# A change to a kernel

A Trainium2 kernel in raw Bass. Each change is traced through the code before it is run; then its result is given, and at the end why.

## The inputs

From the reference program:

~~~python
D_MODEL = 1024
BATCH = 1
SEQ = 2048
DEPTH = 2
CONV_WIDTH = 512
CONV_K = 3
POOL_WINDOWS = (2, 4, 8, 16)
POOL_WIDTH = 512
POOL_GROUP = POOL_WIDTH // len(POOL_WINDOWS)
EVEN_SIZES = (CONV_WIDTH, CONV_WIDTH, CONV_WIDTH, CONV_WIDTH, POOL_WIDTH, POOL_WIDTH)
EVEN_IN = sum(EVEN_SIZES)
EVEN_OUT = CONV_WIDTH + POOL_WIDTH
ATT_HEADS = 8
ATT_KV_HEADS = 2
ATT_HEAD_DIM = 64
ATT_WIDTH = ATT_HEADS * ATT_HEAD_DIM
ATT_KV_WIDTH = ATT_KV_HEADS * ATT_HEAD_DIM
WINDOW = 128
BLOCK = 128
MLSTM_HEADS = 4
MLSTM_QK_DIM = 64
MLSTM_V_DIM = 128
MLSTM_QK_WIDTH = MLSTM_HEADS * MLSTM_QK_DIM
MLSTM_WIDTH = MLSTM_HEADS * MLSTM_V_DIM
CHUNK = 64
ODD_SIZES = (ATT_WIDTH, ATT_KV_WIDTH, ATT_KV_WIDTH, ATT_WIDTH,
             MLSTM_QK_WIDTH, MLSTM_QK_WIDTH, MLSTM_WIDTH, MLSTM_HEADS, MLSTM_HEADS,
             MLSTM_WIDTH, MLSTM_WIDTH)
ODD_IN = sum(ODD_SIZES)
ODD_OUT = ATT_WIDTH + MLSTM_WIDTH
N_EVEN = (DEPTH + 1) // 2
N_ODD = DEPTH // 2
RMS_EPS = 1e-6
def setup_inputs(seed: int = 0) -> dict:
    key = jax.random.key(seed)
    ks = jax.random.split(key, 16)
    nrm = jax.random.normal
    D = D_MODEL
    return {
        "x": nrm(ks[0], (BATCH, SEQ, D), jnp.float32),
        "even_norm": 1.0 + 0.02 * nrm(ks[1], (N_EVEN, D), jnp.float32),
        "even_w_in": nrm(ks[2], (N_EVEN, D, EVEN_IN), jnp.float32) * D ** -0.5,
        "even_conv_w": nrm(ks[3], (N_EVEN, CONV_K, CONV_WIDTH), jnp.float32) * CONV_K ** -0.5,
        "even_pool_w": nrm(ks[4], (N_EVEN, len(POOL_WINDOWS), POOL_GROUP, POOL_GROUP), jnp.float32) * POOL_GROUP ** -0.5,
        "even_pool_scale": 1.0 + 0.02 * nrm(ks[5], (N_EVEN, POOL_WIDTH), jnp.float32),
        "even_w_out": nrm(ks[6], (N_EVEN, EVEN_OUT, D), jnp.float32) * EVEN_OUT ** -0.5,
        "odd_norm": 1.0 + 0.02 * nrm(ks[7], (N_ODD, D), jnp.float32),
        "odd_w_in": nrm(ks[8], (N_ODD, D, ODD_IN), jnp.float32) * D ** -0.5,
        "odd_i_bias": 0.1 * nrm(ks[9], (N_ODD, MLSTM_HEADS), jnp.float32),
        "odd_f_bias": 3.0 + 0.1 * nrm(ks[10], (N_ODD, MLSTM_HEADS), jnp.float32),
        "odd_sinks": 0.1 * nrm(ks[11], (N_ODD, ATT_HEADS), jnp.float32),
        "odd_w_out": nrm(ks[12], (N_ODD, ODD_OUT, D), jnp.float32) * ODD_OUT ** -0.5,
        "final_norm": 1.0 + 0.02 * nrm(ks[13], (D,), jnp.float32),
    }
def setup_inputs(seed=0):
    import zlib
    import numpy as np
    out = dict(_drawn_inputs(seed))
    spreads = {}
    factors = {'even_pool_scale': 3.672, 'odd_i_bias': 4.489, 'odd_sinks': 53.5, 'final_norm': 7.532}
    for name, (base, spread) in spreads.items():
        noise = np.random.default_rng([zlib.crc32(name.encode()), seed]).standard_normal(out[name].shape)
        drawn = base * np.exp(spread * noise) if base else spread * noise
        out[name] = __import__('jax').numpy.asarray(drawn.astype(out[name].dtype))
    for name, factor in factors.items():
        out[name] = (out[name] * factor).astype(out[name].dtype)
    return out
~~~

## The kernel

This version passes the check below. Parts that the changes do not touch are left out, as marked.

~~~python
from contextlib import ExitStack
import concourse.bass as bass
from concourse import mybir
F32 = mybir.dt.float32
F32R = mybir.dt.float32r
ALU = mybir.AluOpType
ACT = mybir.ActivationFunctionType
AX = mybir.AxisListType
P = 128
D = 1024
S = 2048
TB = 512
NB = S // TB
TT = TB // P
KT = D // P
HALF = D // 2
CONV = 512
GROUPS = 4
HEADS, KVH, HD = 8, 2, 64
MH, MD, ME = 4, 64, 128
# ... lines 21 to 26 left out
U_CONV, U_POOL, U_EOUT = 0, 16, 24
# ... lines 28 to 31 left out
HALVES_OF = (HALVES,) + 3 * (HALVES + 2 * EXTRA,)
HALVES_TO = tuple(sum(HALVES_OF[:b]) for b in range(NB))
# ... lines 34 to 36 left out
STAGES = 5
# ... lines 38 to 49 left out
SUM_TILE = {SUM2: 0, SUM4: 1, SUM1: 2, SUM3: 3}
SUM_PLACE = {SUM3: 0, SUM4: 1, SUM1: 2, SUM2: 3}
ODD_BANK = (2, 0, 2, 0)
Q1, Q2, Q3, Q4, Q5, Q6, Q7 = range(7)
# ... lines 54 to 56 left out
ODD_SUM1, ODD_SUM2, ODD_SUM3, ODD_SUM4 = range(4)
# ... lines 58 to 60 left out
def trunk(nc, x, even_norm, even_w_in, even_conv_w, even_pool_w, even_pool_scale, even_w_out,
# ... lines 62 to 120 left out
    latest = {}
    ring = 0
    for b in range(1, NB):
        for i in range(HALVES_OF[b]):
# ... lines 125 to 132 left out
            turn_of.append(latest[where][1] + 1 if where in latest else 1)
            if not opens:
                follower[latest[where][0]] = n
# ... lines 136 to 142 left out
            latest[where] = (n, turn_of[n])
    staged_upto = [16 * sum(len(halves[j]) for j in range(i % STAGES, i + 1, STAGES)) for i in range(HALVES)]
    ctx = ExitStack()
    with ctx:
        def sb(name, shape, dt=F32):
# ... lines 148 to 162 stand in the diff
        h_hi = sb("h_hi", [P, KT, TB], F32R)
        h_lo = sb("h_lo", [P, KT, TB], F32R)
        y_hi = sb("y_hi", [P, KT, TB], F32R)
        y_lo = sb("y_lo", [P, KT, TB], F32R)
        xin = sb("xin", [P, TT, D])
        mixed = xin[:, :, :].rearrange("p t d -> p (t d)").rearrange("p (k t) -> p k t", k=KT)
# ... lines 169 to 190 stand in the diff
        places = [t[:, :] for t in slots] + spares + combined
        w_hi = [t[:, 0:HALF] for t in places]
        w_lo = [t[:, HALF:2 * HALF] for t in places]
        k_hh = [keys[:, 0, g, :] for g in range(KVH)]
        k_ll = [keys[:, 1, g, :] for g in range(KVH)]
        q_mem = proj[:, 0:2 * TB].rearrange("p (j t) -> p j t", j=2)
        k_mem = proj[:, 2 * TB:4 * TB].rearrange("p (j t) -> p j t", j=2)
        v_mem = proj[:, 4 * TB:].rearrange("p (c h e) -> p c h e", c=TT, h=MH)
        PW = TB + 16
        distance, window = proj[:, 0:2 * P], proj[:, 2 * P:4 * P]
        temps = [[t[:, PW * i:PW * (i + 1)] for t in (work, proj)] for i in range(5)]
        conv_u, (conv_y, conv_c, conv_t, conv_g) = temps[0], [[t[:, 0:TB] for t in two] for two in temps[1:]]
        pool_u, pool_t, pool_g, pool_s, pool_d = temps
        pool_diff = [(pool_s, pool_d)[(g + 1) % 2][g % 2] for g in range(GROUPS)]
        xs = [work[:, D * i:D * i + D] for i in range(2)]
        scores = work[:, 0:4 * TB].rearrange("p (i k) -> p i k", i=8)
        p_hi, p_lo = y_hi[:, 6:8, :], y_lo[:, 6:8, :]
        low_rows = [work[0:HD, 4 * TB + TB * i:5 * TB + TB * i] for i in range(2)]
        row_bc = [work[:, 768 * i:768 * i + 512].rearrange("p (h t) -> p h t", h=MH) for i in range(2)]
        inter_bc = [work[:, 768 * i + 512:768 * i + 768].rearrange("p (h t) -> p h t", h=2) for i in range(2)]
# ... lines 211 to 231 stand in the diff
        rows_t = work[0:64 + MH, 3328:3840]
        row_u, row_w, row_den = [rows_t[32 * i:32 * i + MH, :] for i in range(3)]
# ... lines 234 to 241 stand in the diff
        v_diff, v_diff_lo = [mixed[:, i, :].rearrange("p (t g d) -> p t g d", t=TT, g=KVH) for i in range(2)]
        v_step = ((slice(0, 1), v_att[:, 0:1, :, :]), (slice(1, TT), v_turn[:, :, :, :]))
        step_of = (v_att[:, 0],) + tuple(v_turn[:, i] for i in range(TT - 1))
        gate_tanh = [proj[:, i * TB:(i + 1) * TB] for i in range(2)]
        gate_a, gate_b = proj[:, 2 * TB:3 * TB], proj[:, 3 * TB:4 * TB]
        att_gate = proj[:, 4 * TB:8 * TB].rearrange("p (j t) -> p j t", j=4)
        att_early, att_late = att_gate[:, :, 0:2 * P], att_gate[:, :, 2 * P:TB]
        mem_early, mem_late = mixed[:, 4:8, 0:2 * P], mixed[:, 4:8, 2 * P:TB]
        odd_sum = {ODD_SUM1: proj[:, 0:2 * TB].rearrange("p (k t) -> p k t", k=4),
                   ODD_SUM2: proj[:, 2 * TB:4 * TB].rearrange("p (k t) -> p k t", k=4),
                   ODD_SUM3: att_early, ODD_SUM4: att_late}
        sum_keys = [keys_flat[:, 2 * HALF * i:2 * HALF * (i + 1)].rearrange("p (k t) -> p k t", k=4) for i in range(2)]
        odd_hi = {ODD_SUM1: sum_keys[0], ODD_SUM2: y_hi[:, 4:8, 0:2 * P],
                  ODD_SUM3: y_hi[:, 0:4, 2 * P:TB], ODD_SUM4: y_hi[:, 4:8, 2 * P:TB]}
        odd_lo = {ODD_SUM1: sum_keys[1], ODD_SUM2: y_lo[:, 4:8, 0:2 * P],
                  ODD_SUM3: y_lo[:, 0:4, 2 * P:TB], ODD_SUM4: y_lo[:, 4:8, 2 * P:TB]}
        last_hi = {ODD_SUM1: sum_keys[0], ODD_SUM2: y_hi[:, 4:8, 2 * P:TB],
                   ODD_SUM3: y_hi[:, 0:4, 2 * P:TB], ODD_SUM4: y_hi[:, 0:4, 0:2 * P]}
        last_lo = {ODD_SUM1: sum_keys[1], ODD_SUM2: y_lo[:, 4:8, 2 * P:TB],
                   ODD_SUM3: y_lo[:, 0:4, 2 * P:TB], ODD_SUM4: y_lo[:, 0:4, 0:2 * P]}
        bank = [ctx.enter_context(nc.psum_tensor(f"bank{i}", [P, 512], F32)) for i in range(2)]
        pair_a = ctx.enter_context(nc.psum_tensor("pair_a", [P, 2, 512], F32))
        pair_b = ctx.enter_context(nc.psum_tensor("pair_b", [P, 2, 512], F32))
        pair_c = ctx.enter_context(nc.psum_tensor("pair_c", [P, 2, 512], F32))
        banks = [bank[0][:, :], bank[1][:, :], pair_a[:, 0, :], pair_a[:, 1, :],
                 pair_b[:, 0, :], pair_b[:, 1, :], pair_c[:, 0, :], pair_c[:, 1, :]]
        s_staged = [sem(f"staged{i}") for i in range(STAGES)]
        s_split = sem("split")
        s_half = sem("half_unit_done")
# ... lines 271 to 286 left out
        s_odd_sum_hi = sem("odd_sum_hi")
        s_odd_sum_lo = sem("odd_sum_lo")
        s_odd_part = sem("odd_partial")
        s_odd_copied = sem("odd_first_copied")
        s_odd_twelve = sem("odd_products_summed")
# ... lines 292 to 298 stand in the diff
        s_const = sem("consts")
        s_gain = sem("gain_in")
        s_pool = sem("pool_setup")
        s_vset = sem("vec_setup")
        s_sq = sem("squares")
# ... lines 304 to 308 left out
        s_whi = sem("w_hi")
# ... lines 310 to 331 left out
        s_q_plain = sem("q_plain")
# ... lines 333 to 338 left out
        s_v_att = sem("v_att")
# ... lines 340 to 368 left out
        s_root = sem("root")
        s_square_sum = sem("square_sum")
        s_first = sem("eps_added")
        s_first_square = sem("first_square")
# ... lines 373 to 375 left out
        s_norm = sem("out_normed")
        s_store = [sem(f"stored{i}") for i in range(TT)]
# ... lines 378 to 391 left out
        def half_at(b, u, h):
            return HALVES_TO[b] + 2 * u + h + (EXTRA if b and u >= U_DV else 0)
        def wait_unit(eng, b, u):
            eng.wait_ge(s_half, half_at(b, u, 1) + 1)
        def wait_product(eng, b, p):
            eng.wait_ge(s_half, HALVES_TO[b] + 2 * U_EOUT + 4 * (p + 1))
        def odd_product_at(b, q):
# ... lines 399 to 404 stand in the diff
            if tt < TT - 1:
                product -= 0 if opening_block(b) else VALUES
                eng.wait_ge(s_tile, TILES_TO[b] + 3 * product + tt + 1)
            else:
                wait_unit(eng, b, last_unit[product])
        @block.sync
        def _(sp):
            def stage_half(i):
                for src, parts, c, width in halves[i]:
                    dst = stage[i % STAGES][parts]
                    if c is not None:
                        dst = dst.rearrange("p (k c) -> p k c", k=4)[:, :, c:c + width]
                    sp.dma_start(dst, src).then_inc(s_staged[i % STAGES], 16)
            def load_half(n):
                sp.dma_start(places[place_of[n]].bitcast(F32), later[n]).then_inc(s_slot[place_of[n]], 16)
            def load_raw(layer, place, k):
# ... lines 421 to 427 left out
                for parts, row, n in rows:
                    sp.dma_start(stage[place][parts], w[row:row + n, col:col + HALF]).then_inc(s_raw[place], 16)
            def save_combined(n):
                sp.wait_ge(s_comb_split, n + 1)
# ... lines 432 to 435 left out
            def next_odd_raw(n):
                sp.wait_ge(s_odd_saved, 32 * (n + 1))
                if n + 4 < 16:
                    load_raw(1, n % 4, n // 4 + 1)
            def save_odd(n):
                sp.wait_ge(s_comb_split, 16 + n + 1)
                dst = combined_dram[1, n % 4, n // 4]
                sp.dma_start(dst[:, 0:HALF], stage[4]).then_inc(s_odd_saved, 16)
                sp.dma_start(dst[:, HALF:2 * HALF], stage[n % 4]).then_inc(s_odd_saved, 16)
            x_rows = x[0]
            def load_first_x(tt):
                sp.dma_start(xin[:, tt, :], x_rows[tt * P:tt * P + P, :]).then_inc(s_x[tt], 16)
            load_first_x(0)
            load_first_x(1)
            sp.dma_start(gain[:, :], even_norm[0].partition_broadcast(P)).then_inc(s_gain, 16)
# ... lines 451 to 457 left out
            for i in range(HALVES):
                sp.wait_ge(s_split, i + 1)
                if i + STAGES < HALVES:
                    stage_half(i + STAGES)
                sp.dma_start(split_dram[i], slots[i % SLOTS0][:, :].bitcast(F32)).then_inc(s_saved[i % SLOTS0], 16)
            for i in range(SLOTS0):
                sp.wait_ge(s_saved[i], 16 * (HALVES // SLOTS0))
                sp.wait_ge(s_half, HALVES - SLOTS0 + i + 1)
                load_half(first_ring[i])
            for b in range(1, NB):
                for i in range(HALVES_OF[b]):
                    if b == 1:
# ... lines 470 to 474 left out
                        if i == 46:
                            for place in range(2):
                                sp.wait_ge(s_comb_saved[place], 16 * 8)
# ... lines 478 to 487 left out
                        if i == SAVED_AT:
                            sp.wait_ge(s_odd_saved, 32 * 16)
                    if SPLIT_OUT <= b < NB - 1 and i == X_AT:
                        sp.wait_ge(s_x_moved, 2 * (b - SPLIT_OUT))
                        for t2 in range(2):
                            sp.dma_start(x_early[:, t2, :], x_rows[(b + 1) * TB + (2 + t2) * P:(b + 1) * TB + (3 + t2) * P, :]
                                         ).then_inc(s_x[2 + t2], 16)
                    n = HALVES_TO[b] - HALVES + i
                    if i in (KEY_AT, SPARE_AT):
                        sp.wait_ge(s_half, HALVES + n)
                        opening = first_key[2 * (b - 1):2 * b] if i == KEY_AT else first_spare[SPARES * (b - 1):SPARES * b]
                        for first in opening:
                            load_half(first)
# ... lines 501 to 506 stand in the diff
        def _(pool):
            g = nc.gpsimd
            n = [0]
            def step(ins):
                n[0] += 1
# ... lines 512 to 518 left out
            step(g.memset(ident[:, :], 0.0))
            select(ident[:, :], ALU.not_equal, 1.0, 0, [[-1, P]], 1)
            assert n[0] == IDENT_STEPS
            step(g.memset(power[:, :], -0.5))
# ... lines 523 to 536 left out
            def root_of(count, ph, tt, half0, half1):
                o = rs[:, tt, ph:ph + 1]
                pool.wait_ge(s_sq, half0)
                g.tensor_tensor(o, sums[:, ph, tt, 0:1], eps[:, :], ALU.add).then_inc(s_first, 1)
                pool.wait_ge(s_first, count - TT + 1)
                pool.wait_ge(s_sq, half1)
                g.tensor_tensor(o, o, sums[:, ph, tt, 1:2], ALU.add).then_inc(s_square_sum, 1)
                pool.wait_ge(s_square_sum, count - TT + 1)
                g.tensor_tensor(o, o, power[:, :], ALU.pow).then_inc(s_root, 1)
            def odd_root(b, tt):
                if opening_block(b):
                    half0, half1 = tt + 1, 4 + tt + 1
                else:
                    half0, half1 = ((1, 3), (2, 4), (5, 6), (7, 8))[tt]
# ... lines 551 to 556 left out
            def split(i):
                sg, sl = i % STAGES, i % SLOTS0
                pool.wait_ge(s_staged[sg], staged_upto[i])
                if i >= SLOTS0:
                    pool.wait_ge(s_half, i - SLOTS0 + 1)
                    pool.wait_ge(s_saved[sl], 16 * (i // SLOTS0))
                g.tensor_scalar(w_hi[sl], stage[sg], 1.0, 0.0, ALU.mult, ALU.add).then_inc(s_whi, 1)
                pool.wait_ge(s_whi, i + 1)
                g.tensor_tensor(w_lo[sl], stage[sg], w_hi[sl].bitcast(F32), ALU.subtract).then_inc(s_split, 1)
            def first_root(tt):
                pool.wait_ge(s_first_sum, tt + 1)
                g.tensor_tensor(rs[:, tt, 0:1], rs[:, tt, 0:1], power[:, :], ALU.pow).then_inc(s_root, 1)
# ... lines 569 to 597 left out
            def combine(layer, k):
                n = 16 * layer + 4 * k
                for place in range(4):
                    rows = 32 if layer and place in (T1, T3) else 16
                    pool.wait_ge(s_raw[place], 64 * layer + rows * (k + 1))
# ... lines 603 to 610 left out
            def split_combined(k):
                for place in range(4):
# ... lines 613 to 616 left out
                    g.tensor_scalar(c_hi, stage[place], 1.0, 0.0, ALU.mult, ALU.add).then_inc(s_comb_hi, 1)
                    pool.wait_ge(s_comb_hi, m + 1)
                    g.tensor_tensor(c_lo, stage[place], c_hi.bitcast(F32), ALU.subtract).then_inc(s_comb_split, 1)
            def split_in_place(k):
                for place in range(4):
# ... lines 622 to 624 left out
                    g.tensor_scalar(stage[4].bitcast(F32R), stage[place], 1.0, 0.0, ALU.mult, ALU.add).then_inc(s_comb_hi, 1)
                    pool.wait_ge(s_comb_hi, 16 + m + 1)
                    g.tensor_tensor(stage[place].bitcast(F32R), stage[place], stage[4], ALU.subtract).then_inc(s_comb_split, 1)
            def odd_sums(b):
# ... lines 629 to 638 left out
                g.tensor_tensor(odd_sum[ODD_SUM4], mem_early, odd_sum[ODD_SUM2], ALU.subtract).then_inc(s_odd_sums, 1)
            def odd_adds(b):
                m = b - SPLIT_OUT
                for tt in range(2):
                    pool.wait_ge(s_odd_twelve, m * 4 + tt + 1)
                    pool.wait_ge(s_odd_part, m * 8 + 5 + tt)
                    r12 = res[:, tt, HALF:D]
                    g.tensor_tensor(r12, r12, total[tt], ALU.add).then_inc(s_pool_part, 1)
                for t2 in range(2):
                    pool.wait_ge(s_odd_twelve, m * 4 + 2 + t2 + 1)
                    pool.wait_ge(s_odd_part, m * 8 + 7 + t2)
                    for n in range(2):
                        rest = res[:, 2 + t2, n * HALF:(n + 1) * HALF]
                        g.tensor_tensor(rest, rest, total[t2], ALU.add).then_inc(s_whole_p, 1)
            def odd_final_roots(b):
                first_square = b * 24 + 8 + (8 if b == NB - 1 else 12)
# ... lines 655 to 661 stand in the diff
                        combine(0, k)
                        split_combined(k)
                for tt in range(TT):
                    odd_root(b, tt)
                if b == 1:
# ... lines 667 to 669 left out
                if b < NB - 1:
                    odd_sums(b)
                    for tt in range(TT):
                        half = b * 24 + 16 + (1, 3, 7, 9)[tt]
                        root_of(b * 12 + 2 * TT + tt, 0, tt, half, half + 1)
                    odd_adds(b)
                odd_final_roots(b)
                if b < NB - 1:
                    pool.wait_ge(s_hlo, 2 * (b * 8 + 3 * TT))
                    for t2 in range(2):
                        pool.wait_ge(s_x[2 + t2], b * 16 + 32)
                        g.tensor_scalar(xin[:, 2 + t2, :], x_early[:, t2, :], 1.0, 0.0, ALU.mult, ALU.add).then_inc(s_x_moved, 1)
        @block.tensor
        def _(pe):
            t = nc.tensor
            def mm3(dst, l_hi, l_lo, r_hi, r_lo, start, stop):
                t.matmul(dst, l_hi, r_hi, start=start, stop=False)
                t.matmul(dst, l_hi, r_lo, start=False, stop=False)
                return t.matmul(dst, l_lo, r_hi, start=False, stop=stop)
# ... lines 689 to 707 left out
            def body(b, opening, closing):
                def place(i):
                    return i % SLOTS if opening else place_of[HALVES_TO[b] - HALVES + i]
                def slot(i):
                    if opening:
                        pe.wait_ge(s_split, i + 1)
                    else:
                        pe.wait_ge(s_slot[place(i)], 16 * turn_of[HALVES_TO[b] - HALVES + i])
                def at(u, h):
                    return 2 * u + h + (0 if opening or u < U_DV else EXTRA)
                def chan_half(u, h, dst, part):
                    sl = place(at(u, h))
# ... lines 720 to 728 left out
                def token_part(u, kp, kk, tt, src_hi, src_lo, base, start, stop):
                    sl, a, k = place(at(u, kk)), slice(tt * P, (tt + 1) * P), 2 * kp + kk
# ... lines 731 to 835 left out
                def product_part(p, k, t2, src_hi, src_lo, row, col, dst):
                    sl, a = place(2 * U_EOUT + 4 * p + k), slice(col + t2 * P, col + (t2 + 1) * P)
# ... lines 838 to 1037 left out
                def odd_part(q, k, t2, src_hi, src_lo, dst):
                    sl, a = place(odd_product_at(b, q) - HALVES_TO[b] + k), slice(t2 * P, (t2 + 1) * P)
                    return mm3(banks[dst + t2], src_hi[:, k, a], src_lo[:, k, a], w_hi[sl], w_lo[sl], k == 0, k == 3)
# ... lines 1041 to 1048 left out
                def last_products():
                    def added(q):
                        pe.wait_ge(s_odd_part, m * 8 + LAST_PARTS[q])
# ... lines 1052 to 1056 left out
                    odd_product(Q6, last_hi[ODD_SUM2], last_lo[ODD_SUM2], 4)
                    pe.wait_ge(s_gated, b * 8 + 8)
                    summed(ODD_SUM3)
                    odd_product(Q7, last_hi[ODD_SUM3], last_lo[ODD_SUM3], 0)
                    summed(ODD_SUM1)
                    added(Q4)
                    odd_product(Q5, last_hi[ODD_SUM1], last_lo[ODD_SUM1], 6)
                    pe.wait_ge(s_odd_copied, m * 2 + 2)
# ... lines 1065 to 1078 stand in the diff
                        pe.wait_ge(s_odd_twelve, m * 4 + 2)
                    elif tt >= 2:
                        pe.wait_ge(s_hlo, 2 * (b * 8 + 2 * TT + tt - 2) + 2)
                    transposes(b * 8 + 2 * TT + tt, tt, first_bank=NEXT_BANK[tt])
                if b >= SPLIT_OUT:
                    m = b - SPLIT_OUT
# ... lines 1085 to 1095 left out
                    pe.wait_ge(s_odd_part, m * 8 + 2)
                    odd_product(Q6, odd_hi[ODD_SUM2], odd_lo[ODD_SUM2], 4)
                    pe.wait_ge(s_odd_part, m * 8 + 8)
# ... lines 1099 to 1104 left out
                    pe.wait_ge(s_odd_sum_lo, m * 4 + ODD_SUM4 + 1)
# ... lines 1106 to 1134 left out
        def _(act):
            a = nc.scalar
            def load_gain(scaled, vector):
                if scaled is not None:
                    act.wait_ge(s_xs, scaled)
                act.dma_start(gain[:, :], vector.partition_broadcast(P)).then_inc(s_gain, 16)
# ... lines 1141 to 1149 left out
            for tt in range(TT):
                act.sem_inc(s_store[tt], 1)
            def square(number, ph, src, tt, hf, row=None, opening=False, steps=1):
                if number is not None:
                    act.wait_ge(s_sq, number)
                a.activation(norm_squares if opening or ph == 1 else end_squares, src[:, tt if row is None else row, hf * HALF:(hf + 1) * HALF], ACT.Square,
                             scale=float(D) ** -0.5, accum_out=sums[:, ph, tt, hf:hf + 1]).then_inc(s_sq, steps)
            def evacuate(count, tt, base=0, first_bank=None):
                bk = base + 2 * (tt % 2) if first_bank is None else first_bank
                for hb in range(2):
                    act.wait_ge(s_xt, 2 * count + hb + 1)
                    a.activation(h_hi[:, 4 * hb:4 * hb + 4, tt * P:(tt + 1) * P],
                                 banks[bk + hb].rearrange("p (k t) -> p k t", k=4),
                                 ACT.Copy).then_inc(s_hhi, 1)
# ... lines 1164 to 1175 left out
            def body(b, closing):
                sq = b * 24 + 8
                for c in range(4):
# ... lines 1179 to 1181 left out
                    a.activation(conv_c[c % 2], banks[4 * (c % 2)], ACT.Copy).then_inc(s_conv_c, 1)
                    wait_unit(act, b, U_CONV + 4 * c + 3)
                    a.activation(conv_t[c % 2], banks[4 * (c % 2) + 3], ACT.Tanh, scale=0.5).then_inc(s_conv_t, 1)
                for g in range(GROUPS):
# ... lines 1186 to 1189 left out
                    a.activation(pool_t[g % 2][:, 0:TB], banks[2 * (g % 2) + 1], ACT.Tanh,
                                 scale=0.5).then_inc(s_pool_t, 1)
# ... lines 1192 to 1204 left out
                else:
                    for i in (SUM1, SUM2, SUM4, SUM3):
                        act.wait_ge(s_sums, b * 4 - 4 + 4)
                        place, cols4 = SUM_PLACE[i], slice(SUM_TILE[i] * P, (SUM_TILE[i] + 1) * P)
# ... lines 1209 to 1288 left out
                def mem_exp(c):
# ... lines 1290 to 1292 left out
                    for h in range(MH):
                        last = a.activation(decay_w[:, h, :], row_bc[c % 2][:, h, :], ACT.Exp,
                                            bias=cols[:, c % 2, h:h + 1])
# ... lines 1296 to 1321 left out
                a.activation(v_att[:, 1:TT + 1, :, 0:HD], banks[2].rearrange("p (t g d) -> p t g d", t=TT, g=KVH),
                             ACT.Copy).then_inc(s_v_att, 1)
# ... lines 1324 to 1332 left out
                def att_exp(p):
                    q = p % 2
                    act.wait_ge(s_att_max, b * 8 + p + 1)
                    for j in range(4):
                        a.activation(scores[:, 4 * q + j, 0:P], scores[:, 4 * q + j, 0:P], ACT.Exp,
                                     bias=sm[:, q, 4 + j:5 + j], accum_out=sm[:, q, 8 + j:9 + j])
                    a.activation(sm[:, q, 12:16], sm[:, q, 16:20], ACT.Exp).then_inc(s_att_exp, 1)
                def mem_round(j):
                    act.wait_ge(s_mem_full, b * 4 + j + 1)
                    a.activation(y_hi[:, 4 + j, :], mixed[:, 4 + j, :], ACT.Copy).then_inc(s_mem_rounded, 1)
                for s in range(12):
                    if s == 1:
                        mem_out(3)
                    if 3 <= s < PIECES + 3:
# ... lines 1347 to 1350 left out
                        a.activation(low_rows[p % 2], banks[2 + p % 2][HD:P], ACT.Copy).then_inc(s_att_low, 1)
                    if 2 <= s < PIECES + 2:
                        act.wait_ge(s_ab, b * 8 + s - 1)
                        a.activation(p_hi[:, 0, :], pair_c[:, s % 2, :], ACT.Copy).then_inc(s_p_hi, 1)
# ... lines 1355 to 1369 left out
                    a.activation(gate_tanh[s % 2], banks[s % 2], ACT.Tanh, scale=0.5).then_inc(s_gate_t, 1)
# ... lines 1371 to 1379 left out
            def store(b, tt, n):
                act.wait_ge(s_norm, b * 4 + n + 1)
                act.dma_start(out_rows[bass.ds(b * TB + tt * P, P), :], res[:, tt, :]).then_inc(s_store[tt], 16)
            def plain_end(b, sq):
                for j in range(4):
                    act.wait_ge(s_att_y, b * 4 + j + 1)
                    a.activation(y_hi[:, j, :], att_gate[:, j, :], ACT.Copy).then_inc(s_att_yhi, 1)
# ... lines 1387 to 1403 left out
                act.dma_start(gain[:, :], odd_norm[0].partition_broadcast(P)).then_inc(s_gain, 16)
            def last_end(b, sq):
                m = b - SPLIT_OUT
                def sum_hi(i):
# ... lines 1408 to 1410 left out
                    if i == ODD_SUM4:
                        wait_odd_product(act, b, Q1)
                    a.activation(last_hi[i], odd_sum[i], ACT.Copy).then_inc(s_odd_sum_hi, 1)
                def last_square(i, parts, tt, hf):
                    act.wait_ge(s_odd_part, m * 8 + parts)
                    square(sq + i, 2, res, tt, hf)
                for j in range(4):
                    act.wait_ge(s_att_y, b * 4 + j + 1)
                    a.activation(y_hi[:, j, 0:2 * P], att_early[:, j, :], ACT.Copy).then_inc(s_att_yhi, 1)
                act.wait_ge(s_att_out, b * 8 + 8)
                sum_hi(ODD_SUM2)
                sum_hi(ODD_SUM3)
                sum_hi(ODD_SUM1)
                wait_odd_product(act, b, Q1)
                for tt in range(2):
                    a.activation(total[tt], banks[2 + tt], ACT.Copy).then_inc(s_odd_copied, 1)
# ... lines 1427 to 1438 stand in the diff
                count = [sq]
                def next_square(ph, src, tt, hf, row=None):
                    square(count[0], ph, src, tt, hf, row)
                    count[0] += 1
                def x_squares(tt):
                    act.wait_ge(s_x[tt], b * 16 + 32)
                    for hf in range(2):
                        next_square(0, xin if tt < 2 else x_early, tt, hf, tt % 2)
                def sum_hi(i):
# ... lines 1448 to 1450 left out
                    if i == ODD_SUM4:
                        wait_odd_product(act, b, Q4)
                    a.activation(odd_hi[i], odd_sum[i], ACT.Copy).then_inc(s_odd_sum_hi, 1)
                for j in range(4):
                    act.wait_ge(s_att_y, b * 4 + j + 1)
                    a.activation(y_hi[:, j, 0:2 * P], att_early[:, j, :], ACT.Copy).then_inc(s_att_yhi, 1)
# ... lines 1457 to 1465 left out
                for tt in range(2):
                    a.activation(total[tt], banks[2 + tt], ACT.Copy).then_inc(s_odd_copied, 1)
# ... lines 1468 to 1483 left out
                act.dma_start(gain[:, :], odd_norm[0].partition_broadcast(P)).then_inc(s_gain, 16)
            for b in range(NB):
                body(b, b == NB - 1)
            for tt in range(TT):
                act.wait_ge(s_store[tt], 16 * (NB + (tt == 1)) + 1)
        @block.vector
        def _(dve):
            v = nc.vector
            def scale(count, ph, src, tt, row=None):
                if tt >= 2:
                    dve.wait_ge(s_xt, 2 * (count - 2) + 2)
                v.scalar_tensor_tensor(xs[tt % 2], src[:, tt if row is None else row, :], rs[:, tt, ph:ph + 1], gain[:, :],
                                       ALU.mult, ALU.mult).then_inc(s_xs, 1)
# ... lines 1497 to 1503 left out
            def even_norm_tiles(first_tile, roots, gain_loads, base=0):
                dve.wait_ge(s_gain, gain_loads)
                for tt in range(TT):
                    dve.wait_ge(s_root, roots + tt + 1)
# ... lines 1508 to 1511 left out
            def first_square(tt):
                half = xin[:, tt, HALF:D]
                dve.wait_ge(s_x[tt], 16)
                v.scalar_tensor_tensor(xs[tt][:, HALF:D], half, 1.0 / D, half, ALU.mult, ALU.mult,
                                       accum_out=sums[:, 0, tt, 1:2]).then_inc(s_first_square, 1)
            def first_root(tt):
# ... lines 1518 to 1520 left out
                dve.wait_ge(s_sq, (1, 2, 4, 6)[tt])
                v.tensor_scalar(o, sums[:, 0, tt, 0:1], sums[:, 0, tt, 1:2], EPS, ALU.add, ALU.add).then_inc(s_first_sum, 1)
# ... lines 1523 to 1526 left out
            for tt in range(2):
                dve.wait_ge(s_root, tt + 1)
# ... lines 1529 to 1531 left out
            for tt in range(2, TT):
                first_root(tt)
                dve.wait_ge(s_root, tt + 1)
# ... lines 1535 to 1539 left out
            v.tensor_scalar(pool_sc[:, :], pool_sc[:, :], 0.5, None, ALU.mult).then_inc(s_vset, 1)
            v.tensor_scalar(neg_sink[:, :], neg_sink[:, :], -1.0, None, ALU.mult).then_inc(s_vset, 1)
            for h in range(HEADS):
                v.scalar_tensor_tensor(bias[:, h, :], distance, -2.0 ** (-8.0 * (h + 1) / HEADS), window,
                                       ALU.mult, ALU.add).then_inc(s_vset, 1)
# ... lines 1545 to 1556 left out
            def body(b, closing):
# ... lines 1558 to 1657 left out
                else:
                    def sum_lo(i):
                        place, cols4 = SUM_PLACE[i], slice(SUM_TILE[i] * P, (SUM_TILE[i] + 1) * P)
# ... lines 1661 to 1665 left out
                    part = lambda n: b * 14 - 14 + n
# ... lines 1667 to 1843 left out
                for c in range(1, TT):
                    mem_pre(c)
                    query_lo(c - 1)
                    if c == 1:
                        dve.wait_ge(s_v_att, b + 1)
                        v.tensor_tensor(v_att[:, 1:TT + 1, :, HD:2 * HD],
                                        banks[2].rearrange("p (t g d) -> p t g d", t=TT, g=KVH),
                                        v_att[:, 1:TT + 1, :, 0:HD].bitcast(F32), ALU.subtract).then_inc(s_v_lo, 1)
# ... lines 1852 to 1881 left out
                def split_p(p):
# ... lines 1883 to 1887 left out
                    v.scalar_tensor_tensor(by_head(p_hi[:, 1, :]), mask, 0.0, by_head(src), ALU.is_lt, ALU.mult).then_inc(s_p_lo, 1)
                    dve.wait_ge(s_p_lo, b * 24 + 3 * p + 1)
                    v.scalar_tensor_tensor(by_head(p_lo[:, 1, :]), mask, 0.0, by_head(p_lo[:, 0, :].bitcast(F32)),
                                           ALU.is_lt, ALU.mult).then_inc(s_p_lo, 1)
# ... lines 1892 to 1901 left out
                def gate(u):
                    if u < 8 and u % 2 == 1:
# ... lines 1904 to 1908 left out
                        v.scalar_tensor_tensor(gate_b, gate_tanh[1], 1.0, banks[1], ALU.add, ALU.mult).then_inc(s_gated, 1)
                    if 2 <= u <= 8 and u % 2 == 0:
# ... lines 1911 to 1913 left out
                        v.scalar_tensor_tensor(mixed[:, 4 + j, :], gate_a, 0.25, gate_b, ALU.mult,
                                               ALU.mult).then_inc(s_mem_full, 1)
# ... lines 1916 to 1918 left out
                    if u >= 8:
                        dve.wait_ge(s_gate_t, b * 12 + u + 1)
                        v.scalar_tensor_tensor(att_gate[:, u - 8, :], gate_tanh[u % 2], 1.0, banks[u % 2],
                                               ALU.add, ALU.mult).then_inc(s_gated, 1)
# ... lines 1923 to 1939 left out
                for j in range(4):
                    g = att_gate[:, j, :]
                    v.scalar_tensor_tensor(g, mixed[:, j, :], 0.5, g, ALU.mult, ALU.mult).then_inc(s_att_y, 1)
                early = slice(0, TB if b < SPLIT_OUT else 2 * P)
                for j in range(4):
                    dve.wait_ge(s_att_yhi, b * 4 + j + 1)
                    v.tensor_tensor(y_lo[:, j, early], att_gate[:, j, early], y_hi[:, j, early].bitcast(F32),
                                    ALU.subtract).then_inc(s_yo, 1)
                def residual1(n, tt):
# ... lines 1949 to 1958 stand in the diff
                                           ALU.mult, ALU.mult).then_inc(s_norm, 1)
                def last_stage(m):
                    latest = {}
                    parts = [m * 8]
                    def add(tt, n, term):
                        r = res[:, tt, n * HALF:(n + 1) * HALF]
                        if (tt, n) in latest:
                            dve.wait_ge(s_odd_part, latest[tt, n])
                        v.tensor_tensor(r, r, term, ALU.add).then_inc(s_odd_part, 1)
                        parts[0] += 1
                        latest[tt, n] = parts[0]
                    def sum_lo(i):
                        dve.wait_ge(s_odd_sum_hi, m * 4 + LAST_SUMS.index(i) + 1)
                        v.tensor_tensor(last_lo[i], odd_sum[i], last_hi[i].bitcast(F32), ALU.subtract).then_inc(s_odd_sum_lo, 1)
# ... lines 1973 to 1981 left out
                    v.tensor_tensor(odd_sum[ODD_SUM4], mem_early, odd_sum[ODD_SUM2], ALU.subtract).then_inc(s_odd_sums, 1)
# ... lines 1983 to 1992 left out
                    for tt in range(2):
                        dve.wait_ge(s_odd_part, m * 8 + LAST_PARTS[Q1])
                        v.tensor_tensor(total[tt], total[tt], banks[4 + tt], ALU.add).then_inc(s_odd_twelve, 1)
# ... lines 1996 to 1998 left out
                    for tt in range(2):
                        for n in range(2):
                            add(2 + tt, n, total[tt])
                    wait_odd_product(dve, b, Q7)
# ... lines 2003 to 2008 left out
                    dve.wait_ge(s_gain, b * 48 + 48)
                    final_scale(2, 0)
                    final_scale(3, 1)
                    wait_odd_product(dve, b, Q2)
                    for tt in range(2):
# ... lines 2014 to 2025 stand in the diff
                    if closing:
                        last_stage(m)
                        return
                    def odd_lo_of(i):
                        dve.wait_ge(s_odd_sum_hi, m * 4 + i + 1)
                        v.tensor_tensor(odd_lo[i], odd_sum[i], odd_hi[i].bitcast(F32), ALU.subtract).then_inc(s_odd_sum_lo, 1)
                    def odd_partial(tt, n, term):
                        r = res[:, tt, n * HALF:(n + 1) * HALF]
                        v.tensor_tensor(r, r, term, ALU.add).then_inc(s_odd_part, 1)
                    def odd_whole(tt, n, term):
                        r = res[:, tt, n * HALF:(n + 1) * HALF]
                        v.tensor_tensor(r, r, term, ALU.add).then_inc(s_whole_d, 1)
                    def next_scale(tt):
                        dve.wait_ge(s_root, b * 12 + 2 * TT + tt + 1)
                        scale(tile2 + tt, 0, xin if tt < 2 else x_early, tt, tt % 2)
# ... lines 2041 to 2052 left out
                    for tt in range(2):
                        dve.wait_ge(s_odd_copied, m * 2 + tt + 1)
                        dve.wait_ge(s_odd_part, m * 8 + tt + 1)
# ... lines 2056 to 2063 left out
                    for tt in range(2):
                        dve.wait_ge(s_whole_d, m * 4 + tt + 1)
                        v.tensor_tensor(total[tt], total[tt], banks[4 + tt], ALU.add).then_inc(s_odd_twelve, 1)
# ... lines 2067 to 2070 left out
                    wait_odd_product(dve, b, Q7)
                    for tt in range(2):
                        dve.wait_ge(s_odd_twelve, m * 4 + tt + 1)
                        dve.wait_ge(s_pool_part, m * 2 + tt + 1)
                        v.tensor_tensor(total[tt], total[tt], banks[6 + tt], ALU.add).then_inc(s_odd_twelve, 1)
# ... lines 2076 to 2078 left out
                    for tt in range(2):
                        wait_odd_product(dve, b, Q3)
# ... lines 2081 to 2117 left out
~~~

## The check

Each version is built for the chip and then run in the instruction-level simulator with its race detector on. The run must end, and the outputs must be finite and agree with the reference within bounds. A version can fail by a data race, a semaphore race, a deadlock, NaN or inf, wrong values, a read of memory that it has not written, or a refusal by the build. The simulator fills memory that was never written with NaN and refuses most reads of bytes that still belong to an earlier tile.

## Change 1, to the kernel above

~~~diff
--- before.py
+++ after.py
@@ -148,15 +148,6 @@
             return ctx.enter_context(nc.sbuf_tensor(name, shape, dt))
         def sem(name):
             return ctx.enter_context(nc.semaphore(name))
-        KW = P + TB
-        corr = sb("corr", [P, GROUPS, 16])
-        pool_hist = sb("pool_hist", [P, GROUPS, 16])
-        causal = sb("causal", [P, P])
-        ident = sb("ident", [P, P])
-        sums = sb("sums", [P, 3, TT, 2])
-        cols = sb("cols", [P, 2, 3 * MH])
-        sm = sb("sm", [P, 2, 20])
-        den = sb("den", [P, 2, MH])
         slots = [sb(f"slot{i}", [P, 2 * HALF], F32R) for i in range(SLOTS)]
         stages = sb("stages", [P, STAGES, HALF])
         stage = [stages[:, i, :] for i in range(STAGES)]
@@ -169,22 +160,14 @@
         gate_rows = mixed[0:MH, 0:4, :]
         res = sb("res", [P, TT, D])
         gain = sb("gain", [P, D])
+        proj = sb("proj", [P, 8 * TB + MH * TT])
         work = sb("work", [P, 8 * TB])
-        keys = sb("keys", [P, 2, KVH, KW], F32R)
-        v_att = sb("v_att", [P, TT + 1, KVH, 2 * HD], F32R)
-        wg = sb("wg", [P, KT, P], F32R)
-        v_turn = sb("v_turn", [P, TT - 1, KVH, 2 * HD], F32R)
-        pool_w_hi = sb("pool_w_hi", [P, GROUPS, P], F32R)
-        pool_w_lo = sb("pool_w_lo", [P, GROUPS, P], F32R)
-        bias = sb("bias", [P, HEADS, 2 * P])
-        q_plain = sb("q_plain", [P, MH, P])
-        q_inter = sb("q_inter", [P, MH, P])
-        k_hist = sb("k_hist", [P, P])
-        proj = sb("proj", [P, 8 * TB + MH * TT])
         x_early = stages[:, 0:4, :].rearrange("p (t s) d -> p t (s d)", t=2)
         sums4 = res[:, :, :].rearrange("p k (s t) -> p k s t", s=4)
         total = [work[:, 2048 + 512 * i:2560 + 512 * i] for i in range(2)]
         q_att = [y_hi, y_lo]
+        KW = P + TB
+        keys = sb("keys", [P, 2, KVH, KW], F32R)
         keys_flat = keys[:, :, :, :].rearrange("p a g w -> p (a g w)")
         combined = [keys_flat[:, 2 * HALF * i:2 * HALF * (i + 1)] for i in range(2)]
         spares = [t[:, 2 * j:2 * j + 2, :].rearrange("p a t -> p (a t)") for t in (h_hi, h_lo) for j in range(SPARES // 2)]
@@ -211,21 +194,33 @@
         decay_w = work[:, 1536:2048].rearrange("p (h t) -> p h t", h=MH)
         k_wr = work[:, 2048:2304].rearrange("p (h t) -> p h t", h=MH)
         mem_tok = [work[:, 2304 + 512 * i:2816 + 512 * i].rearrange("p (h e) -> p h e", h=MH) for i in range(2)]
+        q_plain = sb("q_plain", [P, MH, P])
         km_hi, km_lo = y_hi[:, 4:6, :], y_lo[:, 4:6, :]
         qp_hi, qp_lo = [t[:, 6, :].rearrange("p (h t) -> p h t", h=MH) for t in (y_hi, y_lo)]
+        q_inter = sb("q_inter", [P, MH, P])
+        k_hist = sb("k_hist", [P, P])
+        v_att = sb("v_att", [P, TT + 1, KVH, 2 * HD], F32R)
         state = sb("state", [P, 2, ME + 1])
+        bias = sb("bias", [P, HEADS, 2 * P])
+        causal = sb("causal", [P, P])
+        ident = sb("ident", [P, P])
         ones = sb("ones", [P, TT, MH, 1])
         conv_hist = sb("conv_hist", [P, 4, 2])
+        pool_hist = sb("pool_hist", [P, GROUPS, 16])
         pool_w = res[:, 0, 0:HALF].rearrange("p (g d) -> p g d", g=GROUPS)
+        pool_w_hi = sb("pool_w_hi", [P, GROUPS, P], F32R)
+        pool_w_lo = sb("pool_w_lo", [P, GROUPS, P], F32R)
         conv_w = sb("conv_w", [P, 3, 4])
         fours = sb("fours", [P, 8])
         pool_sc, m_prev = fours[:, 0:GROUPS], fours[0:MH, 4:4 + TT]
+        corr = sb("corr", [P, GROUPS, 16])
         small = sb("small", [P, 8])
         first, power, eps = [small[:, i:i + 1] for i in range(3)]
         carry_m, carry_b = [small[0:MH, i:i + 1] for i in (3, 4)]
         gate_bias = small[0:32 + MH, 5:6]
         neg_sink = sb("neg_sink", [P, HEADS])
         wg_raw = res[:, 1, 0:KT * 2 * MH].rearrange("p (k c) -> p k c", k=KT)
+        wg = sb("wg", [P, KT, P], F32R)
         ib, fb = gate_bias[0:MH, :], gate_bias[32:32 + MH, :]
         chunk_mask = mixed[0:MH, 7, :]
         gate_sum = work[0:32 + MH, 2304:2816]
@@ -234,8 +229,13 @@
         row_t = mixed[0:MH, 4, :]
         row_c = mixed[0:MH, 5, :]
         row_m = mixed[0:MH, 6, :]
+        cols = sb("cols", [P, 2, 3 * MH])
+        den = sb("den", [P, 2, MH])
+        sums = sb("sums", [P, 3, TT, 2])
         rs = sb("rs", [P, TT, 3])
         inv_sum = sb("inv_sum", [P, 4, 4])
+        sm = sb("sm", [P, 2, 20])
+        v_turn = sb("v_turn", [P, TT - 1, KVH, 2 * HD], F32R)
         norm_squares, end_squares = proj[:, 3072:3584], work[:, 3072:3584]
         cv_chan = mixed[:, 2, :]
         diff_hi, diff_lo = [[t[:, 4 + g, :] for g in range(GROUPS)] for t in (y_hi, y_lo)]
@@ -292,7 +292,9 @@
         s_pool_part = sem("pool_partial")
         s_whole_d = sem("whole_by_dve")
         s_whole_p = sem("whole_by_pool")
-        s_three = sem("first_tile_of_q3")
+        s_three = sem("pieces_of_q3")
+        s_gained = sem("last_tile_times_gain")
+        s_last_half = sem("last_half_normed")
         s_seven = sem("first_tile_of_p7")
         s_x = [sem(f"x_in{i}") for i in range(TT)]
         s_x_moved = sem("x_moved")
@@ -399,6 +401,7 @@
             return HALVES_TO[b] + 2 * U_OOUT + EXTRA + 4 * ODD_ORDER[b].index(q)
         def wait_odd_product(eng, b, q):
             eng.wait_ge(s_half, odd_product_at(b, q) + 4)
+        QUARTER = HALF // 2
         OUT0, OUT1, VALUES, OUT2, OUT3 = range(5)
         last_unit = (U_EOUT + 3, U_EOUT + 7, U_DV + 3, U_OOUT + 3, U_OOUT + 7)
         def wait_tile(eng, b, product, tt):
@@ -501,6 +504,8 @@
                     if n in follower:
                         sp.wait_ge(s_half, HALVES + n + 1)
                         load_half(follower[n])
+            sp.wait_ge(s_norm, NB * 4 - 1)
+            sp.dma_start(out[0][S - 4 * P:S - 3 * P, :], res[:, 0, :]).then_inc(s_store[0], 16)
             sp.wait_ge(s_norm, NB * 4)
             sp.dma_start(out[0][S - 3 * P:S - 2 * P, 0:HALF], res[:, 1, 0:HALF]).then_inc(s_store[1], 16)
         @block.gpsimd
@@ -655,7 +660,20 @@
                 first_root = b * 12 + (2 if b == NB - 1 else 3) * TT
                 for i, tt in enumerate((2, 3, 0, 1)):
                     half0, half1 = ((5, 7), (6, 8), (1, 3), (2, 4))[tt] if b == NB - 1 else ((1, 11), (2, 12), (7, 8), (9, 10))[tt]
-                    root_of(first_root + i, 2, tt, first_square + half0, first_square + half1)
+                    if b < NB - 1 or tt != 1:
+                        root_of(first_root + i, 2, tt, first_square + half0, first_square + half1)
+                if b == NB - 1:
+                    o, counted = rs[:, 1, 2:3], first_root + TT - 1 - TT
+                    pool.wait_ge(s_sq, first_square + 6)
+                    g.tensor_tensor(o, sums[:, 2, 1, 0:1], eps[:, :], ALU.add).then_inc(s_first, 1)
+                    pool.wait_ge(s_first, counted + 1)
+                    pool.wait_ge(s_sq, first_square + 8)
+                    g.tensor_tensor(o, o, sums[:, 2, 1, 1:2], ALU.add).then_inc(s_square_sum, 1)
+                    pool.wait_ge(s_square_sum, counted + 1)
+                    pool.wait_ge(s_sq, first_square + 9)
+                    g.tensor_tensor(o, o, sums[:, 0, 1, 0:1], ALU.add).then_inc(s_square_sum, 1)
+                    pool.wait_ge(s_square_sum, counted + 2)
+                    g.tensor_tensor(o, o, power[:, :], ALU.pow).then_inc(s_root, 1)
             for b in range(1, NB):
                 if b == 1:
                     for k in range(4):
@@ -1065,14 +1083,19 @@
                     odd_product(Q2, y_hi[:, 4:8, early], y_lo[:, 4:8, early], 2)
                     summed(ODD_SUM4)
                     pe.wait_ge(s_odd_twelve, m * 4 + 2)
-                    for t2 in range(2):
+                    for k in range(4):
+                        slot(odd_product_at(b, Q3) - HALVES_TO[b] + k)
+                        last = odd_part(Q3, k, 0, last_hi[ODD_SUM4], last_lo[ODD_SUM4], 4)
+                    last.then_inc(s_three, 1)
+                    added(Q7)
+                    for part in (slice(0, QUARTER), slice(QUARTER, HALF)):
                         for k in range(4):
-                            if t2 == 0:
-                                slot(odd_product_at(b, Q3) - HALVES_TO[b] + k)
-                            last = odd_part(Q3, k, t2, last_hi[ODD_SUM4], last_lo[ODD_SUM4], 4)
-                            if t2 == 1:
+                            sl, a = place(odd_product_at(b, Q3) - HALVES_TO[b] + k), slice(P, 2 * P)
+                            last = mm3(banks[5 if part.start == 0 else 1][:, part], last_hi[ODD_SUM4][:, k, a], last_lo[ODD_SUM4][:, k, a],
+                                       w_hi[sl][:, part], w_lo[sl][:, part], k == 0, k == 3)
+                            if part.stop == HALF:
                                 last.then_inc(s_half, 1)
-                        if t2 == 0:
+                        if part.start == 0:
                             last.then_inc(s_three, 1)
                 def next_transposes(tt):
                     if tt == 1:
@@ -1427,12 +1450,21 @@
                 sum_hi(ODD_SUM4)
                 for i, (parts, tt, hf) in enumerate(((11, 2, 0), (13, 3, 0), (15, 2, 1), (16, 3, 1))):
                     last_square(i, parts, tt, hf)
+                last_square(4, 19, 0, 0)
+                last_square(5, 20, 1, 0)
                 store(b, 2, 0)
                 store(b, 3, 1)
-                for i, (parts, tt, hf) in enumerate(((19, 0, 0), (20, 1, 0), (21, 0, 1), (22, 1, 1))):
-                    last_square(4 + i, parts, tt, hf)
-                store(b, 0, 2)
-                act.wait_ge(s_norm, b * 4 + 5)
+                last_square(6, 21, 0, 1)
+                for i in range(2):
+                    c = slice(HALF + QUARTER * i, HALF + QUARTER * (i + 1))
+                    act.wait_ge(s_odd_part, m * 8 + 22 + i)
+                    act.wait_ge(s_sq, sq + 7 + i)
+                    a.activation(end_squares[:, 0:QUARTER], res[:, 1, c], ACT.Square, scale=float(D) ** -0.5,
+                                 accum_out=(sums[:, 2, 1, 1:2], sums[:, 0, 1, 0:1])[i]).then_inc(s_sq, 1)
+                act.wait_ge(s_gained, 3)
+                act.wait_ge(s_root, b * 12 + 2 * TT + 4)
+                a.activation(res[:, 1, HALF:D], total[1], ACT.Copy, scale=rs[:, 1, 2:3]).then_inc(s_last_half, 1)
+                act.wait_ge(s_last_half, 1)
                 act.dma_start(out_rows[b * TB + P:b * TB + 2 * P, HALF:D], res[:, 1, HALF:D]).then_inc(s_store[1], 16)
             def seven_end(b, sq):
                 m = b - SPLIT_OUT
@@ -1949,10 +1981,6 @@
                     wait_tile(dve, b, OUT2 + n, tt)
                     c = slice(n * 512, n * 512 + 512)
                     v.tensor_tensor(res[:, tt, c], banks[4 * n + tt], res[:, tt, c], ALU.add).then_inc(s_fin, 1)
-                def final_half(tt, hf):
-                    c = slice(hf * HALF, (hf + 1) * HALF)
-                    v.scalar_tensor_tensor(res[:, tt, c], res[:, tt, c], rs[:, tt, 2:3], gain[:, c],
-                                           ALU.mult, ALU.mult).then_inc(s_norm, 1)
                 def final_scale(tt, n):
                     dve.wait_ge(s_root, b * 12 + (2 if closing else 3) * TT + n + 1)
                     v.scalar_tensor_tensor(res[:, tt, :], res[:, tt, :], rs[:, tt, 2:3], gain[:, :],
@@ -2014,12 +2042,23 @@
                         add(tt, 0, banks[2 + tt])
                     dve.wait_ge(s_three, 1)
                     add(0, 1, banks[4])
-                    wait_odd_product(dve, b, Q3)
-                    add(1, 1, banks[5])
+                    dve.wait_ge(s_odd_part, latest[1, 0])
+                    v.tensor_tensor(total[0], res[:, 1, 0:HALF], gain[:, 0:HALF], ALU.mult).then_inc(s_gained, 1)
+                    for i in range(2):
+                        c, part = slice(HALF + QUARTER * i, HALF + QUARTER * (i + 1)), slice(QUARTER * i, QUARTER * (i + 1))
+                        if i == 0:
+                            dve.wait_ge(s_three, 2)
+                            dve.wait_ge(s_odd_part, latest[1, 1])
+                        else:
+                            wait_odd_product(dve, b, Q3)
+                        v.tensor_tensor(res[:, 1, c], res[:, 1, c], banks[5 if i == 0 else 1][:, part], ALU.add).then_inc(s_odd_part, 1)
+                        parts[0] += 1
+                        dve.wait_ge(s_odd_part, parts[0])
+                        v.tensor_tensor(total[1][:, part], res[:, 1, c], gain[:, c], ALU.mult).then_inc(s_gained, 1)
                     final_scale(0, 2)
+                    dve.wait_ge(s_gained, 1)
                     dve.wait_ge(s_root, b * 12 + 2 * TT + 4)
-                    for hf in range(2):
-                        final_half(1, hf)
+                    v.tensor_scalar(res[:, 1, 0:HALF], total[0], rs[:, 1, 2:3], None, ALU.mult).then_inc(s_norm, 1)
                 if b >= SPLIT_OUT:
                     m = b - SPLIT_OUT
                     tile2 = b * 8 + 2 * TT
~~~

### Trace

**Step 1. Hunks in order.**
- Allocation hunks (148 to 241): the same `sb(...)` names with the same shapes and dtypes, created in another order (`proj`, `keys`, `sums`, `sm`, `v_turn` and so on).
- Semaphores: `s_three` gets a new label; `s_gained` and `s_last_half` are new. `QUARTER` = 256.
- Sync: tile 0 of the last block is stored after `s_norm` 15, on `s_store[0]`.
- GpSimd: in the last block, tile 1's root takes three sums, the third in `sums[:, 0, 1, 0:1]`.
- TensorE: Q3's tile 1 is split into columns 0:256 in bank 5 and 256:512 in bank 1, after `added(Q7)`.
- ScalarE: squares 4 and 5 move ahead of the stores, two quarter squares appear, and the last half is scaled by `Copy`.
- VectorE: `final_half` goes; `total[0]` and `total[1]` hold products with the gain; `s_norm` gets one increment there instead of two.

**Step 2. Allocation order.** Is a name used before it exists? `keys` precedes `keys_flat`, and `proj` precedes `q_mem`. `v_att` and `v_turn` precede `v_step`, `stages` precedes `x_early`, and `h_hi`/`h_lo` precede `spares`. `KW` is set just before `keys`. The tensors are unchanged, so payload bytes do not grow; only padding could shift, and the total cannot be formed. `combined` reaches element 2048 of 2·2·640 = 2560, inside its tensor. Nothing here depends on neighbouring addresses.

**Step 3. PE Q3, tile 0.** For k = 0..3, `slot(...)` waits, then `odd_part(Q3, k, 0, ..., 4)` writes bank 4. The last one raises `s_three` to 1. Bank 4 was read by `total[tt] + banks[4 + tt]`, and the retained `pe.wait_ge(s_odd_twelve, m * 4 + 2)` covers banks 4 and 5.

**Step 4. PE Q3, tile 1.** First part: columns 0:256 of bank 5, 12 matmuls, the last raising `s_three` to 2. Second part: `part.start` = 256 selects bank 1, columns 256:512, and `part.stop == HALF` (512) increments `s_half` once per k, four in all. That is the count the old t2 = 1 loop gave. Weights use `w_hi[sl][:, part]`, and `a` = 128:256 is tile 1's token range. Each part has k == 0 as start and k == 3 as stop. The Trainium skill's PSUM page says a `first_mm` clears the written bits of the whole bank; the halves sit in different banks, so neither clears the other's.

**Step 5. Is bank 1 free?** Q7 went to banks 0 and 1. The guard is `added(Q7)`, a wait for `m * 8 + LAST_PARTS[Q7]`. The table is left out. The numbering can be recovered partly from the squares: (2,0) waits for 11 and (3,0) for 13, which match Q7's four adds, `add(2 + tt, n, banks[tt])`. Squares (2,1) and (3,1) wait for 15 and 16, which count Q5's adds. The intended value is then 14. Could it deadlock? VectorE reaches 20 without any Q3 product, and Q7 precedes Q3 on PE, so no cycle arises. The entry's actual value stays unseen.

**Step 6. VectorE reads against PE writes.** While VectorE reads bank 4 after `s_three` 1, PE writes bank 5. While VectorE reads bank 5 after `s_three` 2, PE writes bank 1. Bank 1 is read after `wait_odd_product(dve, b, Q3)`. The reading expression `banks[5 if i == 0 else 1][:, part]` names exactly the written columns. No same-bank pair is left unordered.

**Step 7. VectorE count.** Q2's adds are 19 and 20 and `add(0, 1, banks[4])` is 21. The quarters increment `s_odd_part` to 22 and 23, and `parts[0]` follows by hand. Quarter 0 waits for `latest[1, 1]`, the previous writer of that half. The line that set it is left out, but an add into (1,1) must precede Q3 for the half to be complete. Quarter 1 touches columns covered by that same wait. Each product with the gain waits for `parts[0]` before reading the new `res`, as the same-engine read-after-write warning requires.

**Step 8. Are `total[0]` and `total[1]` free?** They are `work` columns 2048:2560 and 2560:3072. Their readers were VectorE adds counted at most 20, and the write of `total[0]` waits for `latest[1, 0]` = 20. The write of `total[1]` waits for 22. GpSimd's `odd_adds` runs only for b < NB - 1. `end_squares` starts at 3072, clear of both. `gain` was awaited by `s_gain` b·48+48 before `final_scale(2, 0)`.

**Step 9. ScalarE squares.** Squares 4 and 5 wait for parts 19 and 20. VectorE's two earlier `final_scale` calls need roots from squares 0 to 3 only, so moving them before the stores makes no cycle. With `sq` matching `first_square` = 88, the sequence gives 93, 94, 95 (tile 0, second half), then quarters 96 and 97. The quarter waits `sq + 7 + i` order the overwrites of `end_squares`. They wait for parts 22 and 23, matching Step 7.

**Step 10. GpSimd roots.** Tile 0 uses (5, 7), meaning squares i = 4 and i = 6, both tile 0. Tile 1 waits +6, +8, +9: half 0, quarter 0, quarter 1. `first_root` = 44 and `counted` = 43. Old `root_of` at count 47 waited `s_first` 44, and the new one waits 43+1 = 44. `s_square_sum` reaches 44, then 45, as awaited. `s_root` ends at 48 = b·12+2·TT+4. The borrowed `sums[:, 0, 1, 0:1]` held the norm sum for this block's x, consumed by a root before this block's work; nothing printed reads it afterwards.

**Step 11. Final writes.** ScalarE's `Copy` reads `total[1]` after `s_gained` 3, with `scale=rs[:, 1, 2:3]` after `s_root` 48. A per-partition pointer scale is legal by the ScalarE page. It overwrites `res[:, 1, HALF:D]`; VectorE's readers ended with `s_gained` 3 and ScalarE's own squares ended before the root. VectorE writes `res[:, 1, 0:HALF]` from `total[0]` after `s_gained` 1 and the same root; square 5, the other reader, precedes that root. Arithmetic stays res · gain · rs.

**Step 12. Stores.** `s_norm` in the last block: 13, 14 for tiles 2 and 3, 15 for tile 0, 16 for tile 1's first half. Sync's 15 and 16 therefore match. Rows S-512:S-384 are tile 0 at 3·512. The last half goes out on ScalarE's queue after `s_last_half` 1. `s_store[0]`: 1 + 3·16 + 16 = 65, awaited 65. `s_store[1]`: 1 + 3·16 + 32 = 81, awaited 16·5+1 = 81. Could Sync's increment meet an earlier wait on `s_store[0]`? It is issued only after `final_scale(0, 2)`, later than every write of tile 0 that such a wait protects. No printed line still calls `final_half` or awaits `s_norm` 17.

**Step 13. Weighing.** Every printed count, bank and column range agrees. The riskiest new access is PE's write of bank 1 beside VectorE's reading of Q7, closed by `added(Q7)`, with its table entry unseen. The next is the reused `total` pair, closed by the `s_odd_part` waits. The forecast is that this version will pass.

Verdict before the run: it passes the check (chance of passing: 88 in 100).

### Result

The version passed the check. It also gave the right result on a Trainium2 chip.

## Why change 1 passed

A near version failed with a data race:

~~~text
PsumBankConflict: PSUM bank conflict (core 0): DVE READ(pair_b) and the earlier PE WRITE(pair_b) both use PSUM bank 5, partitions 0-31, and nothing orders them: the earlier instruction is PE instruction #7574 and engine DVE is only synchronized with PE instructions through #7562.
Prior Instruction I-11834 :  PE Matmult out=[dt.float32@pair_b_set+768:[[1024, 128], [1, 256]]] in=[dt.float32r@slot5_set+256:[[1024, 128], [1, 256]], dt.float32r@y_lo_set+1664:[[4096, 128], [1, 128]]] start_tensor_calc=False stop_tensor_calc=True tile_size=(128, 128) tile_position=(0, 0)  update:S[half_unit_done]++1
[cut]
~~~

From that version to this one:

~~~diff
--- before.py
+++ after.py
@@ -1088,8 +1088,9 @@
                         last = odd_part(Q3, k, 0, last_hi[ODD_SUM4], last_lo[ODD_SUM4], 4)
                     last.then_inc(s_three, 1)
+                    added(Q7)
                     for part in (slice(0, QUARTER), slice(QUARTER, HALF)):
                         for k in range(4):
                             sl, a = place(odd_product_at(b, Q3) - HALVES_TO[b] + k), slice(P, 2 * P)
-                            last = mm3(banks[5][:, part], last_hi[ODD_SUM4][:, k, a], last_lo[ODD_SUM4][:, k, a],
+                            last = mm3(banks[5 if part.start == 0 else 1][:, part], last_hi[ODD_SUM4][:, k, a], last_lo[ODD_SUM4][:, k, a],
                                        w_hi[sl][:, part], w_lo[sl][:, part], k == 0, k == 3)
                             if part.stop == HALF:
@@ -2051,5 +2052,5 @@
                         else:
                             wait_odd_product(dve, b, Q3)
-                        v.tensor_tensor(res[:, 1, c], res[:, 1, c], banks[5][:, part], ALU.add).then_inc(s_odd_part, 1)
+                        v.tensor_tensor(res[:, 1, c], res[:, 1, c], banks[5 if i == 0 else 1][:, part], ALU.add).then_inc(s_odd_part, 1)
                         parts[0] += 1
                         dve.wait_ge(s_odd_part, parts[0])
~~~

This holds because the two halves of Q3's second tile land in different PSUM banks. The first part fills columns 0:256 of bank 5 and raises `s_three` to 2. VectorE then adds that quarter, and nothing orders this add against PE's 12 matmuls of the second part. `banks[5 if part.start == 0 else 1][:, part]` sends those to bank 1, and the matching VectorE operand reads bank 1 only after `wait_odd_product(dve, b, Q3)`.

In the near version both parts used `banks[5]`. Its message names a PE write at `pair_b_set+768`, which is 512 + 256: bank 5, column 256, the second part. VectorE was synchronized through #7562 and the write is #7574, exactly 12 matmuls later, one whole part. The DVE read is likely the first quarter's add after `dve.wait_ge(s_three, 2)`; the cut message does not print it. Disjoint columns do not help. The message states the conflict by bank and partitions, and the Trainium skill's PSUM page says that on the chip a different address in the same bank and quadrant still collides.

Moving to bank 1 creates a new duty: Q7's result there must be consumed first. `added(Q7)` makes PE wait on `s_odd_part` before overwriting it. What would happen with the bank changed and that wait absent is not run.

The trace in hindsight. The forecast was right. Step 6 decided it: reads of bank 5 meet writes to bank 1 only. Step 4 also names the separate banks, but for written bits; the failure shown by the near version is the engine conflict of Step 6.

Recounted: the parts have 12 matmuls each; `s_half` gains four; squares end at 97; `s_first` is awaited at 44 and `s_square_sum` at 44 and 45; the root reaches 48; the stores end at 65 and 81.

Step 5 rested on the left-out `LAST_PARTS` and inferred 14. The pass shows that the wait suffices without a deadlock, but does not print the entry. Step 7 relied on the left-out line setting `latest[1, 1]`, and Step 9 assumed `sq` equals 88; the pass is consistent with both.

To carry over. When a matmul output is split so that another engine can start on the first piece early, check that the pieces still being written lie in another PSUM bank or quadrant, since disjoint columns of one bank and quadrant conflict. Then check that the borrowed bank's last reader is awaited before the first new write.
